# A change to a kernel

A Trainium2 kernel in raw Bass. Each change is traced through the code before it is run; then its result is given, and at the end why.

## The inputs

From the reference program:

~~~python
D_MODEL = 1024
BATCH = 1
SEQ = 256
DEPTH = 1
GRID_W = 64
CTX_LEN = 256
NH_M = 4
DQK_M = D_MODEL // 8
DV_M = D_MODEL // 4
MLSTM_CHUNK = 128
NH_D = 8
DH_D = D_MODEL // 16
Q_BLOCK = 128
ROPE_BASE = 10000.0
N_EXPERTS = 32
TOP_K = 4
D_FF = D_MODEL
SWIGLU_LIMIT = 7.0
SWIGLU_ALPHA = 1.702
EXPERT_BLOCK = 128
NORM_EPS = 1e-6
SPLIT_SIZES = (NH_M * DQK_M, NH_M * DQK_M, NH_M * DV_M, 4 * NH_M, NH_M * DV_M,
               NH_D * 2 * DH_D, NH_D * 2 * DH_D, NH_D * 2 * DH_D, D_MODEL, D_MODEL)
IN_COLS = sum(SPLIT_SIZES)
DEPTH_2 = 2
N_META = 16
BLOCK = 128
PAD = BLOCK - N_META
D_RNN = D_MODEL
LRU_BLOCKS = 8
LRU_BS = D_RNN // LRU_BLOCKS
LRU_C = 8.0
CONV_A = 4
N_Q_HEADS = 16
N_KV_HEADS = 2
HEAD_DIM = 64
Q_PER_KV = N_Q_HEADS // N_KV_HEADS
WINDOW = 128
Q_DIM = N_Q_HEADS * HEAD_DIM
KV_DIM = N_KV_HEADS * HEAD_DIM
EVEN_IN = 2 * D_RNN + Q_DIM + 2 * KV_DIM
EVEN_MIX = D_RNN + Q_DIM
D_SSM = 2 * D_MODEL
SSD_HEADDIM = 64
SSD_HEADS = D_SSM // SSD_HEADDIM
def setup_inputs(seed=0):
    out = dict(first_inputs(seed))
    for name, value in second_inputs(seed + 1).items():
        if name != "x":
            out[name + "_2"] = value
    return out
def setup_inputs(seed=0):
    import zlib
    import numpy as np
    out = dict(_drawn_inputs(seed))
    spreads = {}
    factors = {'mlstm_norm_g': 15.088,
     'diff_norm_g': 9.536,
     'router_b': 3.156,
     'exp_b1': 8.0,
     'exp_b2': 37.553,
     'l0_lru_b_a_2': 40.372,
     'l0_lru_b_x_2': 8.0,
     'l0_ffn_conv_b_2': 5.439,
     'l1_ssm_conv_b_2': 7.747,
     'l1_ffn_conv_b_2': 8.0,
     'norm2_g': 2.673}
    for name, (base, spread) in spreads.items():
        noise = np.random.default_rng([zlib.crc32(name.encode()), seed]).standard_normal(out[name].shape)
        drawn = base * np.exp(spread * noise) if base else spread * noise
        out[name] = jnp.asarray(drawn.astype(out[name].dtype))
    for name, factor in factors.items():
        out[name] = (out[name] * factor).astype(out[name].dtype)
    return out
~~~

## The kernel

This version passes the check below. Parts that the changes do not touch are left out, as marked.

~~~python
import math
from contextlib import ExitStack
import concourse.bass as bass
from concourse import mybir
import numpy as np
F32 = mybir.dt.float32
I32 = mybir.dt.int32
U32 = mybir.dt.uint32
ALU = mybir.AluOpType
ACT = mybir.ActivationFunctionType
AX_X = mybir.AxisListType.X
P = 128
D = 1024
KT = D // P
# ... lines 15 to 26 left out
CHUNK, QUAD = 8, 4
CHUNKS, QUADS = GROUPS // CHUNK, GROUPS // QUAD
# ... lines 29 to 40 left out
ITEMS, STARTS = [], []
# ... lines 42 to 49 left out
ITEM_OF = {g: n for n, (_, gs, _, _) in enumerate(ITEMS) for g in gs}
# ... lines 51 to 59 left out
def quad_due(n):
    done = [q for q in range(QUADS) if ITEM_OF[q * QUAD + QUAD - 1] == n - 2]
# ... lines 62 to 78 left out
L = META + T
# ... lines 80 to 82 left out
FT = FF2 // P
DS = 2 * D
ST = DS // P
# ... lines 86 to 91 left out
R = 6
UW = 2048
NL = 2
def layout(items):
    at, out = 0, {}
# ... lines 97 to 116 left out
        at, n = CONST[name]
# ... lines 118 to 173 left out
def pack_params(i):
    out = np.zeros((P, NPARAM), np.float32)
    def put(name, value):
        at, n = PARAM[name]
        out[:, at:at + n] = np.asarray(value).reshape(-1, n)
    both = np.stack([i["c"][0], i["c_ctx"]])
# ... lines 180 to 201 left out
    for n in (0, 1):
        put(f"f{n}_pre", columns(i[f"l{n}_ffn_pre_norm_2"]))
        put(f"f{n}_post", columns(i[f"l{n}_ffn_post_norm_2"]))
        put(f"f{n}_cw", columns(i[f"l{n}_ffn_conv_w_2"]).reshape(P, 3, 2, FT).transpose(0, 1, 3, 2))
        put(f"f{n}_cb", columns(i[f"l{n}_ffn_conv_b_2"]).reshape(P, 2, FT).transpose(0, 2, 1))
# ... lines 207 to 215 left out
def units(w):
    k, n = w.shape
    return w.reshape(k // P, P, n // 256, 256).transpose(2, 1, 0, 3).reshape(n // 256, P, -1)
def deep_units(w, parts):
# ... lines 220 to 225 stand in the diff
def tokens(x):
    return x.reshape(-1, KT, P).transpose(2, 1, 0)
def lay_out(i):
# ... lines 229 to 232 left out
    swap = np.arange(D).reshape(2, 8, HD).transpose(1, 0, 2).reshape(-1)
    w0 = np.concatenate([w0[:, D:2 * D], w0[:, :D], w0[:, 3 * D:], w0[:, 2 * D:3 * D][:, swap]], axis=1)
    wo0 = np.concatenate([i["l0_w_out_2"][:D], i["l0_w_out_2"][D:][swap]], axis=0)
    w1 = i["l1_w_in_2"]
    merge = [units(i["w_branch_a"][0]), units(i["w_branch_b"][0])]
    out = {
        "xT": tokens(i["x"][0]), "ctxT": tokens(i["ctx"][0]), "metaT": tokens(i["meta_tokens_2"]),
        "params": pack_params(i), "consts": constants(),
        "w_ada": i["ada_w"][0].reshape(KT, P, 3, UW).transpose(2, 0, 1, 3).reshape(24, P, UW),
        "w_proj": np.concatenate([units(a) for a in (q, k, v, o, dq, dk, dv)]),
        "w_gates": gates.reshape(KT, P, 16).transpose(1, 0, 2),
        "w_merge": np.concatenate([units(ga), units(gb), np.stack(merge, axis=1).reshape(8, P, -1)]),
        "w_out": units(i["w_out"][0]),
        "w_router": i["router_w"][0].reshape(KT, P, NE).transpose(1, 0, 2),
        "w_e1": i["exp_w1"][0].reshape(NE, KT, P, 2, 4, 2 * P).transpose(0, 1, 2, 4, 3, 5).reshape(NE, KT, P, -1),
        "w_e2": i["exp_w2"][0].reshape(NE, 4, 2, P, D).transpose(0, 1, 3, 2, 4).reshape(NE, 4, P, -1),
        "b1rows": i["exp_b1"][0], "b2rows": i["exp_b2"][0],
        "w_l0": units(w0),
        "w_lru": np.stack([i["l0_lru_w_a_2"], i["l0_lru_w_x_2"]]).transpose(2, 0, 1, 3),
        "w_l0o": deep_units(wo0, 1),
        "w_l1": units(w1[:, :3 * DS]),
        "w_dt": w1[:, 3 * DS:].reshape(KT, P, SH).transpose(1, 0, 2),
        "w_l1o": deep_units(i["l1_w_out_2"], 1),
# ... lines 256 to 268 stand in the diff
    def __call__(self, ins):
        ins.then_inc(self.sem, 1)
        self.n += 1
        self.eng.wait_ge(self.sem, self.n)
class LoopChain:
    def __init__(self, eng, sem, i, per):
        self.eng, self.sem, self.i, self.per, self.n = eng, sem, i, per, 0
# ... lines 276 to 279 left out
    def end(self):
        assert self.n == self.per, self.n
class Count:
    def __init__(self):
        self.unit = self.tile = self.out = self.norm = 0
def program(nc, dram, out):
    with ExitStack() as ctx:
        def sb(name, shape, dt=F32):
            return ctx.enter_context(nc.sbuf_tensor(name, shape, dt))
        sems = {}
        def sem(name):
            if name not in sems:
                sems[name] = ctx.enter_context(nc.semaphore(name))
            return sems[name]
        ring = sb("ring", [P, R, UW])
# ... lines 295 to 298 left out
        arena = sb("arena", [P, ARENA])
        small = sb("small", [P, 512])
        bank = ctx.enter_context(nc.psum_tensor("bank", [P, 8, 512], F32))
# ... lines 302 to 304 left out
        def take(*shape, at=None):
            n = int(np.prod(shape))
            a = Place.at if at is None else at
            if at is None:
                Place.at += n
            Place.top = max(Place.top, a + n)
            assert a + n <= ARENA, (a + n, ARENA)
            v = arena[:, a:a + n]
            if len(shape) == 2:
                v = v.rearrange("p (a b) -> p a b", a=shape[0])
            if len(shape) == 3:
                v = v.rearrange("p (a b c) -> p a b c", a=shape[0], b=shape[1])
            return v
        def prm(name, a=0, n=1):
            at = PARAM[name][0] + a
            return par[:, at:at + n]
        def cst(name, a=0, n=None):
            at, size = CONST[name]
            return con[:, at + a:at + a + (size if n is None else n)]
        ident, ones = cst("ident"), cst("ones")
        def units_of(name, first, last):
            return [(dram[name][n], UW) for n in range(first, last)]
# ... lines 327 to 329 left out
            if i % 2 == 0:
                stream += units_of("w_merge", i // 2, i // 2 + 1)
# ... lines 332 to 339 stand in the diff
        late = 11264
        ES = len(spare) + R + 1
        order, released, used = [], [], 0
        for n in range(NI + 1):
            if n < NI:
                e, groups, first, last = ITEMS[n]
                if first:
# ... lines 347 to 351 left out
            if n > 0:
                e, groups, first, last = ITEMS[n - 1]
                if first:
# ... lines 355 to 362 left out
        for n, unit in enumerate(order):
# ... lines 364 to 372 left out
        def slot_filled(pe, at):
            u = at.unit
            pe.wait_ge(sem(f"filled{u % R}"), 16 * (u // R + 1))
# ... lines 376 to 382 left out
        def tile_out(eng, at, last_in_unit):
            if last_in_unit:
                at.unit += 1
                eng.wait_ge(sem("unit_used"), at.unit)
# ... lines 387 to 402 left out
        def project(pe, at, n_units, rhs, n, first=None, behind=None, a=0):
            for unit in range(n_units):
                s = slot_filled(pe, at)
                for c in range(2):
                    o = out_bank(pe, at)
                    for k in range(KT):
                        if unit == 0 and c == 0 and first is not None:
                            first(k)
                        mm = pe.matmul(o[:, a:n], ring[:, s, k * 256 + c * P:k * 256 + (c + 1) * P], rhs(k),
                                       start=(k == 0), stop=(k == KT - 1))
                    mm.then_inc(sem("tile_done") if c == 0 else sem("unit_used"), 1)
# ... lines 414 to 419 stand in the diff
                for t in range(tiles):
                    o = out_bank(pe, at)
                    for k in range(KT):
                        mm = pe.matmul(o[:, 0:256], lhs(k, t), ring[:, s, k * 256:(k + 1) * 256],
                                       start=(k == 0), stop=(k == KT - 1))
                    mm.then_inc(sem("tile_done") if t < tiles - 1 else sem("unit_used"), 1)
                    if behind is not None:
                        behind(unit * tiles + t)
                at.unit += 1
        def project_deep(pe, at, parts, kt, rhs, n, outs=KT, first=None, done=None, a=0):
            for out in range(outs):
                o = out_bank(pe, at)
                for part in range(parts):
                    s = slot_filled(pe, at)
                    for k in range(kt):
                        if out == 0 and first is not None:
                            first(part * kt + k)
                        mm = pe.matmul(o[:, a:n], ring[:, s, k * P:(k + 1) * P], rhs(part * kt + k),
                                       start=(part == 0 and k == 0), stop=(part == parts - 1 and k == kt - 1))
                    mm.then_inc(sem("unit_used"), 1)
                    at.unit += 1
                if done is not None:
                    done(out)
        def x_turns(u):
            return (2 * u - 2, 2 * u - 1) if 1 <= u <= 6 else ()
        NB_NORM = 5
        def norm_squares(act, src, dst, tiles=KT):
            for k in range(tiles):
                act.activation(dst(k), src(k), ACT.Square).then_inc(sem("squares"), 1)
        def norm_sums(pe, at, sq, n, tiles=KT):
            for k in range(tiles):
                pe.wait_ge(sem("squares"), at.norm + k + 1)
                mm = pe.matmul(bank[:, NB_NORM, 0:n], ones, sq(k), start=(k == 0), stop=(k == tiles - 1))
            at.norm += tiles
            mm.then_inc(sem("norm_sum"), 1)
        def norm_root(act, at, dst, n, width, a=0):
            at.norm += 1
            act.wait_ge(sem("norm_sum"), at.norm)
            act.activation(dst, bank[:, NB_NORM, a:n], ACT.Sqrt, bias=cst("eps"), scale=1.0 / width)\
               .then_inc(sem("norm_root"), 1)
        def norm_inverse(dve, at, chain, rs):
            at.norm += 1
            dve.wait_ge(sem("norm_root"), at.norm)
# ... lines 463 to 551 left out
        Place.at = 30720
# ... lines 553 to 570 left out
        assert Place.at <= ARENA
        rs2 = small[:, 0:T]
        pgT = small[:, T:2 * T]
        order_i = sb("order_i", [P, NE], I32)
        topi = sb("topi", [P, TT, 8], U32)
        most_i = sb("most_i", [P, 1], I32)
# ... lines 577 to 582 stand in the diff
        ga = take(KT, L)
        xr = take(KT, L + 3)
        xc = take(KT, L)
# ... lines 586 to 588 left out
        q0 = take(KT, T)
# ... lines 590 to 595 left out
        th = sqb
        Place.at = second
        up = take(2, 2, L + 2)
# ... lines 599 to 604 stand in the diff
        xt = take(3, DS)
        dtr = take(L)
        csr = take(L)
# ... lines 608 to 610 left out
        strips = Place.at
# ... lines 612 to 617 left out
        assert strips + 4 * (2 * L + 3) <= strips + (2 + DECAYS) * SEG[2]
# ... lines 619 to 640 left out
        def _(sp):
            def fill(n, src, width):
                if n >= R:
                    sp.wait_ge(sem("unit_used"), n - R + 1)
                sp.dma_start(ring[:, n % R, 0:width], src).then_inc(sem(f"filled{n % R}"), 16)
# ... lines 646 to 652 left out
            for n, (at, j) in enumerate(order):
# ... lines 654 to 664 left out
                else:
                    sp.wait_ge(sem("unit_used"), MOE0 - (MOE0 - 1 - (s - len(spare))) % R)
# ... lines 667 to 671 left out
            with sp.If(most > 0):
                sp.wait_ge(sem("w2_item"), NI)
                sp.nop().then_inc(sem("more_used"), R)
                with sp.Fori(0, MORE) as b:
                    with sp.Fori(0, NE) as r:
                        e = sp.value_load(order_i[0:1, bass.ds(r, 1)], min_val=0, max_val=NE - 1)
                        for j in range(EU):
                            sp.wait_ge(sem("more_used"), (b * NE + r) * EU + (j + 1))
                            name, c = ("w_e1", j) if j < KT else ("w_e2", j - KT)
                            sp.dma_start(ring[:, j % R, :], dram[name][bass.ds(e, 1), c, :, :].rearrange("a p n -> (a p) n"))\
                              .then_inc(sem(f"expert_filled{j % R}"), 16)
                sp.wait_ge(sem("more_used"), R + MORE * NE * EU)
# ... lines 684 to 697 left out
        def _(act):
# ... lines 699 to 701 left out
            act.activation(cact[:, :, :], prm("c", 0, 16).unsqueeze(2).to_broadcast([P, 16, 16]), ACT.Silu).then_inc(sem("c_ready"), 1)
            act.wait_ge(sem("x_loaded"), 32)
            for k in range(KT):
                act.activation(sq.rearrange("p a (b c) -> p (a b) c", c=512)[:, k, 0:T], xT[:, k, :], ACT.Square)
                act.activation(sq.rearrange("p a (b c) -> p (a b) c", c=512)[:, k, T:2 * T], ctxT[:, k, :],
                               ACT.Square).then_inc(sem("squares"), 1)
            act.wait_ge(sem("ones_loaded"), 16)
            norm_root(act, at, rs, 512, D)
            act.wait_ge(sem("unit_used"), KT)
# ... lines 711 to 754 left out
            for i in range(8):
# ... lines 756 to 762 left out
                if i == 3:
                    act.wait_ge(sem("unit_used"), at.unit)
# ... lines 765 to 817 left out
            def sqrt_table():
                act.activation(lamc[:, 6:7], cst("eps"), ACT.Sqrt)
            act.activation(fin_w[:, :], fin_w2[:, :], ACT.Sqrt)
            act.wait_ge(sem("merged"), 1)
            for k in range(KT):
                tile_taken(act, at, k % 2 == 1)
                act.activation(sq2[:, k, :], xT[:, k, :], ACT.Square)
                act.activation(u2T[:, k, :], xT[:, k, :], ACT.Copy, scale=A2[:, k:k + 1]).then_inc(sem("squares"), 1)
            at.norm += 1
            act.wait_ge(sem("norm_sum"), at.norm)
            act.activation(rsc[:, :], bank[:, NB_NORM, 0:TT], ACT.Sqrt, bias=cst("eps"), scale=1.0 / D)\
               .then_inc(sem("norm_root"), 1)
# ... lines 830 to 917 left out
            with act.If(most > 0):
                more_barrier(act, 1)
                with act.Fori(0, MORE) as b:
                    with act.Fori(0, NE) as r:
# ... lines 922 to 930 left out
                        act.wait_ge(sem("more_used"), i * EU + (R + KT))
# ... lines 932 to 936 left out
                        act.wait_ge(sem("more_used"), i * EU + (R + EU))
# ... lines 938 to 948 left out
            def first_tiles():
                for k in range(KT):
                    act.wait_ge(sem("x2_ready"), k + 1)
                    act.activation(ym[:, k, META:], xT[:, k, :], ACT.Copy, scale=fin_g[:, k:k + 1]).then_inc(sem("ug_ready"), 1)
                    act.activation(sqb[:, k, META:], xT[:, k, :], ACT.Square, scale=fin_w[:, k:k + 1]).then_inc(sem("squares"), 1)
                at.h += KT
                at.norm += 1
                act.wait_ge(sem("norm_sum"), at.norm)
                act.activation(rsb[:, 0:META], bank[:, NB_NORM, 0:META], ACT.Sqrt, bias=cst("eps"), scale=1.0 / D)
                act.activation(rsb[:, META:], bank[:, NB_NORM, META:L], ACT.Sqrt, bias=cst("eps2"), scale=1.0 / D)\
                   .then_inc(sem("norm_root"), 1)
                at.norm += 1
                act.wait_ge(sem("norm_sum"), at.norm)
                act.activation(rs2, bank[:, 4, 0:T], ACT.Sqrt, bias=cst("eps"), scale=1.0 / D).then_inc(sem("norm_root"), 1)
            def pre_tiles(g, a=0):
                for k in range(KT):
                    act.wait_ge(sem("h_ready"), at.h + k + 1)
                    act.activation(ym[:, k, a:], hT[:, k, a:], ACT.Copy, scale=prm(g, k)).then_inc(sem("ug_ready"), 1)
                    act.activation(sqb[:, k, a:], hT[:, k, a:], ACT.Square).then_inc(sem("squares"), 1)
                at.h += KT
                norm_root(act, at, rsb[:, a:], L, D, a)
            def result_tiles(parts, g, a=0):
                sqrt_table()
                for k in range(KT):
                    for _ in range(parts - 1):
                        at.unit += 1
                    o, free = tile_out(act, at, True)
# ... lines 976 to 981 stand in the diff
                    if j >= 2:
                        act.wait_ge(sem("ffn_conv"), at.ffn + j - 1)
# ... lines 984 to 989 left out
                    if j >= 1:
                        ffn_gelu(j - 1, a2)
                ffn_gelu(FT - 1, a2)
                at.ffn += FT
            def ffn_gelu(j, a):
                act.wait_ge(sem("ffn_conv"), at.ffn + j + 1)
# ... lines 996 to 1042 left out
            def swa_exp(i):
# ... lines 1044 to 1049 left out
                act.activation(ssk[:, b, 0:n], snm[:, b, 0:n], ACT.Exp, bias=prm("sinks", i)).then_inc(sem("swa_exp"), 1)
# ... lines 1051 to 1067 left out
            for j in range(10):
# ... lines 1069 to 1071 left out
                if j < 8:
                    o, free = tile_out(act, at, j % 2 == 1)
                    act.activation(q0[:, j, 0:T], o[:, 0:T], ACT.Copy)
# ... lines 1075 to 1078 left out
                    swa_result(j - 2)
                if j >= 1:
                    swa_copy(2 * j - 1)
# ... lines 1082 to 1088 stand in the diff
                act.activation(zs[:, n, LATE:], zs[:, n, LATE:], ACT.Silu)
            act.wait_ge(sem("dt_step"), 2)
            act.activation(acl[0:SH, 0:1], prm("a_log")[0:SH, :], ACT.Exp)
            chain(act.activation(dt1[0:SH, :], dtr[0:SH, :], ACT.Abs))
            act.activation(dt1[0:SH, :], dt1[0:SH, :], ACT.Exp, scale=-1.0).then_inc(sem("dt_step"), 1)
            for n in range(2, ST):
                o, free = tile_out(act, at, n % 2 == 1)
                act.activation(zs[:, n, LATE:], o[:, LATE:L], ACT.Silu).then_inc(free, 1)
# ... lines 1097 to 1119 left out
            def ssm_square(n):
                act.wait_ge(sem("ssm_gated"), n + 1)
                act.activation(xb[:, n, LATE:], zs[:, n, LATE:], ACT.Square).then_inc(sem("squares"), 1)
# ... lines 1123 to 1133 left out
            sqrt_table()
            for n in range(ST - 3, ST):
                ssm_square(n)
            act.wait_ge(sem("group_step"), 1)
            act.activation(rs8g[:, LATE:], bank[:, 1, LATE:L], ACT.Sqrt, bias=cst("eps"), scale=1.0 / (DS // SG))\
# ... lines 1139 to 1145 stand in the diff
            chain = Chain(dve, sem("dve_chain"))
            dve.wait_ge(sem("par_loaded"), 16)
            norm_inverse(dve, at, chain, rs)
            def modulation(g, b):
# ... lines 1150 to 1152 left out
                bias = prm("ada_b", 16 * g, 16).rearrange("p (q c) -> p q c", q=4)
# ... lines 1154 to 1157 left out
            for j in range(2):
                chain(dve.scalar_tensor_tensor(out=A1[:, j, :], in0=mod[:, 8:16, j], scalar=1.0,
                                               in1=prm("norm1_g", 0, 8), op0=ALU.add, op1=ALU.mult))
# ... lines 1161 to 1251 left out
            dve.wait_ge(sem("squares"), 2 * KT)
# ... lines 1253 to 1394 left out
            step = Steps()
# ... lines 1396 to 1481 left out
            chain(dve.tensor_tensor(ym[:, :, 0:META], meta, prm("l0_pre", 0, 8).unsqueeze(2).to_broadcast([P, KT, META]), ALU.mult))
            chain(dve.tensor_tensor(sqb[:, :, 0:META], meta, meta, ALU.mult))
# ... lines 1484 to 1488 left out
            def scaled_tile(dst, last_in_unit, a):
                o, free = tile_out(dve, at, last_in_unit)
                dve.tensor_tensor(dst, o[:, a:L], rsb[:, a:], ALU.mult).then_inc(free, 1)
            def pre_norm(dst, a=0, a0=0):
                norm_inverse(dve, at, chain, rsb[:, a:])
                scaled_tile(dst(0), False, max(a, a0))
                for k in range(KT):
# ... lines 1496 to 1505 stand in the diff
                        dve.tensor_tensor(hT[:, k - 1, a:], hT[:, k - 1, a:], ym[:, k - 1, a:], ALU.add)\
                           .then_inc(sem("h_ready"), 1)
                at.post += KT
            def conv(dst, src, w, b, taps, last, a=0):
                chain(dve.tensor_scalar(dst, src[:, a:L], w(0), b, ALU.mult, ALU.add))
                for k in range(1, taps):
                    ins = dve.scalar_tensor_tensor(out=dst, in0=src[:, a + k:k + L], scalar=w(k), in1=dst,
                                                   op0=ALU.mult, op1=ALU.add)
                    if k < taps - 1 or last is None:
# ... lines 1515 to 1520 stand in the diff
                pre_norm(lambda c: up[:, 0, c, 2 + a:], a)
                def gated(j):
                    dve.wait_ge(sem("ffn_gelu"), at.ffn + j + 1)
                    dve.tensor_tensor(actF[:, j, a2:], gl[:, j % 2, a2:], cv[:, j % 2, 1, a2:], ALU.mult)\
                       .then_inc(sem("ffn_act"), 1)
                for j in range(FT):
                    for c in range(2):
# ... lines 1528 to 1532 left out
                        i = 2 * j + c
                        conv(cv[:, j % 2, c, a2:], up[:, j % 2, c, :], lambda k: prm(f"f{n}_cw", k * 44 + i),
# ... lines 1535 to 1542 stand in the diff
            chain(dve.memset(xr[:, :, 0:3], 0.0))
            pre_norm(lambda c: xr[:, c, 3:])
            for n in range(8):
# ... lines 1546 to 1550 left out
                conv(xc[:, n, :], xr[:, n, :], lambda k: prm("lru_cw", k * 8 + n), prm("lru_cb", n), 4, sem("xc_ready"))
# ... lines 1552 to 1555 left out
            chain(dve.tensor_scalar(lru2[:, :], prm("lru_lam", 0, 8), -1.0, 0.0, ALU.mult, ALU.max))
# ... lines 1557 to 1610 left out
            for k in range(KT):
                dve.scalar_tensor_tensor(out=xT[:, k, :], in0=xT[:, k, :], scalar=prm("final_g", k),
                                         in1=rs2, op0=ALU.mult, op1=ALU.mult).then_inc(sem("h_ready"), 1)
# ... lines 1614 to 1622 stand in the diff
            dve.wait_ge(sem("dt_step"), 1)
            dve.tensor_scalar(dtr[0:SH, :], bank[0:SH, 4, 0:L], prm("dt_bias")[0:SH, :], None, ALU.add)\
               .then_inc(sem("dt_step"), 1)
# ... lines 1626 to 1633 left out
            dve.tensor_tensor(diag[0:SH, :, :], csr[0:SH, T:L].unsqueeze(1).to_broadcast([SH, SH, META]),
                              ident[0:SH, 0:SH].unsqueeze(2).to_broadcast([SH, SH, META]), ALU.mult)\
# ... lines 1636 to 1669 left out
            def ssm_clamp(h):
# ... lines 1671 to 1673 left out
                dve.tensor_tensor(dec[:, h % DECAYS, 0:288].rearrange("p (a b) -> p a b", a=2),
                                  bank[:, ROW_BANKS[h % 4], 0:288].rearrange("p (a b) -> p a b", a=2),
                                  csp[:, :, h:h + 1].to_broadcast([P, 2, 144]), ALU.min).then_inc(sem("ssm_clamped"), 1)
# ... lines 1677 to 1699 left out
            ssm_result(ST - 1)
            dve.wait_ge(sem("group_step"), 2)
            dve.reciprocal(rs8g[:, LATE:], rs8g[:, LATE:]).then_inc(sem("group_step"), 1)
            for n in range(ST):
                g = n // 2
                dve.wait_ge(sem("group_spread"), g + 1)
                dve.scalar_tensor_tensor(out=zs[:, n, LATE:], in0=zs[:, n, LATE:], scalar=prm("gnorm", n),
                                         in1=bank[:, g % 6, LATE:L], op0=ALU.mult, op1=ALU.mult).then_inc(sem("zs_ready"), 1)
            for k in range(KT):
# ... lines 1709 to 1717 stand in the diff
            pool.dma_start(wg[:, :, :], dram["w_gates"]).then_inc(sem("con_loaded"), 16)
            pool.dma_start(con[:, FIRST:], dram["consts"][:, FIRST:]).then_inc(sem("con_loaded"), 16)
            pool.dma_start(wr[:, :, :], dram["w_router"]).then_inc(sem("con_loaded"), 16)
# ... lines 1721 to 1728 left out
            pool.wait_ge(sem("norm_root"), 2)
# ... lines 1730 to 1736 left out
                pool.tensor_tensor(xc[:, n, :], xc[:, n, :], ig[:, n, :], ALU.mult).then_inc(sem("lru_gated"), 1)
            for n in range(8):
# ... lines 1739 to 1758 stand in the diff
            def ada_unit(k, b):
                s = slot_filled(pe, at)
                for q in range(4):
                    mm = pe.matmul(bank[q * 32:(q + 1) * 32, b, :],
                                   cact[:, 2 * k:2 * k + 2, :],
                                   ring[:, s, q * 512:(q + 1) * 512], start=(k == 0), stop=(k == KT - 1))
                mm.then_inc(sem("unit_used"), 1)
                at.unit += 1
# ... lines 1767 to 1771 left out
            squares = sq.rearrange("p a (b c) -> p (a b) c", c=512)
            for n in range(KT):
# ... lines 1774 to 1776 left out
                for k in (2 * n - 4, 2 * n - 3) if 2 <= n <= 5 else ():
                    pe.wait_ge(sem("squares"), k + 1)
                    mm = pe.matmul(bank[:, NB_NORM, :], ones, squares[:, k, :], start=(k == 0), stop=(k == KT - 1))
                if n == 5:
                    mm.then_inc(sem("norm_sum"), 1)
# ... lines 1782 to 1790 left out
            project(pe, at, 2, u_lat, T, first=lambda k: pe.wait_ge(sem("u_ready"), k + 1))
# ... lines 1792 to 1835 left out
            def gate_tile(n):
# ... lines 1837 to 1844 left out
                mm.then_inc(sem("tile_done") if n % 2 == 0 else sem("unit_used"), 1)
# ... lines 1846 to 1875 left out
            for k in range(KT):
                pe.wait_ge(sem("squares"), at.norm + k + 1)
# ... lines 1878 to 1886 left out
            pe.matmul(bank[:, 4, 0:2], ones, lamc[:, 0:2], start=True, stop=True).then_inc(sem("lambda_step"), 1)
# ... lines 1888 to 1920 left out
            for k in range(KT):
                pe.wait_ge(sem("squares"), at.norm + k + 1)
# ... lines 1923 to 1932 left out
            for p in range(4):
                project(pe, at, 1, lambda k: aout[:, k, :], T)
                project(pe, at, 1, lambda k: bout[:, k, :], T, first=lambda k: pe.wait_ge(sem("bout_normed"), k + 1))
            pe.wait_ge(sem("merged"), 1)
            def x_routed(k):
                pe.wait_ge(sem("squares"), at.norm + k + 1)
# ... lines 1939 to 1941 left out
                if k == KT - 1:
                    mm.then_inc(sem("norm_sum"), 1)
# ... lines 1944 to 1956 left out
            pe.wait_ge(sem("norm_root"), 2)
# ... lines 1958 to 2033 left out
            def unit(e, j, first):
# ... lines 2035 to 2038 left out
            def w1_step(n, k):
                e, groups, first, last = ITEMS[n]
# ... lines 2041 to 2056 left out
            def w2(n):
                e, groups, first, last = ITEMS[n]
# ... lines 2059 to 2135 left out
            with pe.If(most > 0):
                more_barrier(pe, 1)
                with pe.Fori(0, MORE) as b:
                    with pe.Fori(0, NE) as r:
                        i = b * NE + r
                        def more_unit(j):
                            pe.wait_ge(sem(f"expert_filled{j % R}"), i * (16 * (EU // R)) + 16 * (fills[j % R] + j // R + 1))
# ... lines 2143 to 2187 left out
            at.unit = TAIL0
            def ub_k(k):
                return ub[:, k, :]
            def ub_first(k):
                pe.wait_ge(sem("ub_ready"), at.ub + k + 1)
            def row_sum(k):
                pe.wait_ge(sem("squares"), at.norm + k + 1)
                a = at.a
                mm = pe.matmul(bank[:, NB_NORM, a:L], ones, sqb[:, k, a:], start=(k == 0), stop=(k == KT - 1))
# ... lines 2197 to 2211 stand in the diff
                    pe.wait_ge(sem("ug_ready"), at.ub + k + 1)
                    if k >= 2:
                        row_sum(k - 2)
                s = slot_filled(pe, at)
                for c in range(2):
                    o = out_bank(pe, at)
                    for k in range(KT):
                        if c == 0:
                            unscaled(k)
                        mm = pe.matmul(o[:, a:L], ring[:, s, k * 256 + c * P:k * 256 + (c + 1) * P], ym[:, k, a:],
                                       start=(k == 0), stop=(k == KT - 1))
                    mm.then_inc(sem("tile_done") if c == 0 else sem("unit_used"), 1)
# ... lines 2224 to 2226 left out
                at.unit += 1
            def ffn(a=0, a2=0):
                pre_unit(a)
                project(pe, at, FT - 1, lambda k: ub[:, k, a:], L, first=ub_first, a=a)
# ... lines 2231 to 2239 stand in the diff
                    pe.wait_ge(sem("lru_gate_read"), n - 1)
                b = 2 * (n % 2)
# ... lines 2242 to 2246 left out
            for k in range(KT):
                mm = pe.matmul(bank[:, 4, 0:T], fin_inv[:, k:k + 1].to_broadcast([P, P]), sqb[:, k, META:],
                               start=(k == 0), stop=(k == KT - 1))
            mm.then_inc(sem("norm_sum"), 1)
            pe.wait_ge(sem("lru_loaded"), 16)
            project(pe, at, 3, ub_k, L, first=ub_first, behind=lambda c: lru_gates(c - 1) if c >= 1 else None)
            at.ub += KT
# ... lines 2254 to 2264 left out
            mm.then_inc(sem("unit_used"), 1)
            at.unit += 1
            def q_tile(j):
# ... lines 2268 to 2272 left out
                mm.then_inc(sem("tile_done") if j % 2 == 0 else sem("unit_used"), 1)
# ... lines 2274 to 2342 left out
            pe.matmul(bank[0:META, 3, :], ones[0:SH, 0:META], diag[0:SH, :, :], start=True, stop=True).then_inc(sem("dt_step"), 1)
# ... lines 2344 to 2390 left out
            def group_sum(n):
                pe.wait_ge(sem("squares"), at.norm + n + 1)
# ... lines 2393 to 2439 left out
        chain(dve.scalar_tensor_tensor(out=q, in0=q, scalar=1.0 / n, in1=e, op0=ALU.add, op1=ALU.mult))
    chain(dve.scalar_tensor_tensor(out=q, in0=q, scalar=1.0, in1=s, op0=ALU.add, op1=ALU.mult))
# ... lines 2442 to 2454 left out
~~~

## The check

Each version is built for the chip and then run in the instruction-level simulator with its race detector on. The run must end, and the outputs must be finite and agree with the reference within bounds. A version can fail by a data race, a semaphore race, a deadlock, NaN or inf, wrong values, a read of memory that it has not written, or a refusal by the build. The simulator fills memory that was never written with NaN and refuses most reads of bytes that still belong to an earlier tile.

## Change 1, to the kernel above

~~~diff
--- before.py
+++ after.py
@@ -220,6 +220,10 @@
     k, n = w.shape
     kt = k // P // parts
     return w.reshape(parts, kt, P, n // P, P).transpose(3, 0, 2, 1, 4).reshape(n // P * parts, P, kt * P)
+def pair_units(w):
+    k, n = w.shape
+    blocks = w.reshape(k // (2 * P), 2, P, n // (2 * P), 2, P).transpose(3, 4, 1, 2, 0, 5).reshape(n // (2 * P), 2, 2, P, -1)
+    return np.stack([blocks[:, 1, 0], blocks[:, 0, 0], blocks[:, 0, 1], blocks[:, 1, 1]], axis=1).reshape(n // (2 * P) * 4, P, -1)
 def interleave(w):
     k, n = w.shape
     return w.reshape(k, 2, n // 256, P).transpose(0, 2, 1, 3).reshape(k, n)
@@ -256,13 +260,15 @@
     }
     for n in (0, 1):
         out[f"w_up{n}"] = units(interleave(i[f"l{n}_ffn_w_up_2"]))
-        out[f"w_down{n}"] = deep_units(i[f"l{n}_ffn_w_down_2"], 2)
+        out[f"w_down{n}"] = pair_units(i[f"l{n}_ffn_w_down_2"])
     return {name: np.ascontiguousarray(a) for name, a in out.items()}
 ARENA = 31744
 LATE, LAST = META - 2, META
 LAST_PHASE = 5
 DECAYS = 6
 MERGE0 = (56, 48, 80)
+PAIRS = FT // 2
+SEVEN_BANKS = ((0, 1, 2), (3, 4, 6))
 class Chain:
     def __init__(self, eng, sem):
         self.eng, self.sem, self.n = eng, sem, 0
@@ -332,8 +338,9 @@
         stream += units_of("w_merge", 4, 16) + units_of("w_out", 0, 4)
         MOE0 = len(stream)
         EU = 12
-        tail = []
+        tail, first_unit = [], {}
         for name in ("w_l0", "w_l0o", "w_up0", "w_down0", "w_l1", "w_l1o", "w_up1", "w_down1"):
+            first_unit[name] = MOE0 + len(tail)
             tail += [(dram[name][n], dram[name].shape[2]) for n in range(dram[name].shape[0])]
         TAIL0 = MOE0
         spare = [9216, 15360, 17408, 19456, 21504, 26624, 28672]
@@ -414,6 +421,58 @@
                     if behind is not None:
                         behind(2 * unit + c)
                 at.unit += 1
+        def weight_sum(n, i):
+            w = even[:, i, :] if n % 2 == 0 else odd1 if i == 0 else odd[:, i - 1, :]
+            return w.rearrange("p (q m) -> p q m", m=P)
+        def ring_block(s):
+            return ring[:, s, 0:PAIRS * P].rearrange("p (q m) -> p q m", m=P)
+        def halves(x, j, l, a):
+            h = (L - a) // 2
+            return x.rearrange("p (q j) t -> p q j t", j=2)[:, :, j, a + l * h:a + (l + 1) * h]
+        def project_pairs(pe, at, a, act0, sum0):
+            h = (L - a) // 2
+            b11, b21, b22 = halves(actF, 0, 0, a), halves(actF, 1, 0, a), halves(actF, 1, 1, a)
+            for o in range(KT // 2):
+                n = at.pair
+                low, mid, high = SEVEN_BANKS[n % 2]
+                a11, a12, a22 = [ring_block((at.unit + i) % R) for i in (1, 2, 3)]
+                def filled(i):
+                    pe.wait_ge(sem(f"filled{(at.unit + i) % R}"), 16 * ((at.unit + i) // R + 1))
+                def product(b, part, w, x, qs, act=None):
+                    for q in qs:
+                        if act is not None:
+                            pe.wait_ge(sem("ffn_act"), act0 + 2 * q + act)
+                        mm = pe.matmul(bank[:, b, part * h:(part + 1) * h], w[:, q, :], x[:, q, 0:h],
+                                       start=(q == 0), stop=(q == PAIRS - 1))
+                    return mm
+                every, rest = range(PAIRS), range(PAIRS)
+                if n >= 2:
+                    pe.wait_ge(sem("pair_step"), 2 * n - 2)
+                filled(1)
+                if o == 0:
+                    rest = range(PAIRS - 1, PAIRS)
+                    product(low, 0, a11, b11, range(PAIRS - 1), 1)
+                    pe.wait_ge(sem("down_sums"), 4 * n + 2)
+                    pe.wait_ge(sem("act_sums"), sum0 + PAIRS // 2)
+                    product(mid, 1, weight_sum(n, 0), asum[:, 0], range(PAIRS - 1))
+                    filled(3)
+                    product(high, 1, a22, asum[:, 3], range(PAIRS - 1))
+                pe.wait_ge(sem("down_sums"), 4 * n + 3)
+                product(low, 0, a11, b11, rest, 1 if o == 0 else None).then_inc(sem("unit_used"), 1)
+                filled(2)
+                product(low, 1, a12, b21, every, 2 if o == 0 else None).then_inc(sem("unit_used"), 1)
+                pe.wait_ge(sem("down_sums"), 4 * n + 4)
+                if o == 0:
+                    pe.wait_ge(sem("act_sums"), sum0 + PAIRS // 2 + 1)
+                product(low, 2, weight_sum(n, 1), asum[:, 1], every[0:1]).then_inc(sem("unit_used"), 1)
+                product(low, 2, weight_sum(n, 1), asum[:, 1], every[1:]).then_inc(sem("pair_banks"), 1)
+                product(mid, 1, weight_sum(n, 0), asum[:, 0], rest)
+                product(mid, 0, weight_sum(n, 2), asum[:, 2], every).then_inc(sem("pair_banks"), 1)
+                filled(3)
+                product(high, 1, a22, asum[:, 3], rest)
+                product(high, 0, weight_sum(n, 3), b22, every).then_inc(sem("unit_used"), 1)
+                at.unit += 4
+                at.pair += 1
         def project_tokens(pe, at, n_units, lhs, tiles, behind=None):
             for unit in range(n_units):
                 s = slot_filled(pe, at)
@@ -577,6 +636,7 @@
         Place.at = 0
         ub = take(KT, L)
         sqb = take(KT, L)
+        ym_at = Place.at
         ym = take(KT, L)
         rsb = take(L)
         second = Place.at
@@ -599,6 +659,11 @@
         cv = take(2, 2, L)
         gl = take(2, L)
         actF = take(FT, L)
+        asum = take(4, PAIRS, L // 2)
+        even = take(4, PAIRS * P)
+        odd = take(3, PAIRS * P)
+        odd1 = take(PAIRS * P, at=second)
+        assert PAIRS * P <= 2 * 2 * (L + 2) + 2 * 2 * L
         Place.at = second
         zs = take(ST, L)
         xb = take(CT, L)
@@ -976,6 +1041,22 @@
                     act.activation(sqb[:, k, a:], o[:, a:L], ACT.Square).then_inc(sem("squares"), 1)
                     act.activation(ym[:, k, a:], o[:, a:L], ACT.Copy, scale=prm(g, k)).then_inc(free, 1)
                 norm_root(act, at, rsb[:, a:], L, D, a)
+            at.pair = 0
+            def pair_tiles(a):
+                h = (L - a) // 2
+                for o in range(KT // 2):
+                    low = SEVEN_BANKS[at.pair % 2][0]
+                    act.wait_ge(sem("pair_banks"), 2 * at.pair + 1)
+                    act.activation(ym[:, 2 * o, a:].rearrange("p (l t) -> p l t", l=2),
+                                   bank[:, low, 0:h].unsqueeze(1).to_broadcast([P, 2, h]), ACT.Copy).then_inc(sem("pair_step"), 1)
+                    if o == 0:
+                        sqrt_table()
+                    at.pair += 1
+                    act.wait_ge(sem("pair_step"), 2 * at.pair)
+                    for k in (2 * o, 2 * o + 1):
+                        act.activation(sqb[:, k, a:], ym[:, k, a:], ACT.Square).then_inc(sem("squares"), 1)
+                at.unit += 2 * KT
+                norm_root(act, at, rsb[:, a:], L, D, a)
             def ffn(n, a=0, a2=0):
                 pre_tiles(f"f{n}_pre", a)
                 for j in range(FT):
@@ -1082,7 +1163,7 @@
             swa_result(8)
             result_tiles(1, "l0_post")
             ffn(0)
-            result_tiles(2, "f0_post")
+            pair_tiles(0)
             pre_tiles("l1_pre")
             for n in range(2):
                 tile_taken(act, at, n == 1)
@@ -1139,7 +1220,7 @@
                .then_inc(sem("group_step"), 1)
             result_tiles(1, "l1_post", LATE)
             ffn(1, LATE, LAST)
-            result_tiles(2, "f1_post", LAST)
+            pair_tiles(LAST)
         @block.vector
         def _(dve):
             at = Count()
@@ -1496,10 +1577,13 @@
                     dve.tensor_tensor(ub[:, k, a:], ym[:, k, a:], rsb[:, a:], ALU.mult).then_inc(sem("ub_ready"), 1)
                 scaled_tile(dst(1), True, max(a, a0))
             at.post = 0
-            def post_norm(a=0):
+            def post_norm(a=0, g=None):
                 norm_inverse(dve, at, chain, rsb[:, a:])
                 for k in range(KT + 1):
-                    if k < KT:
+                    if k < KT and g is not None:
+                        dve.scalar_tensor_tensor(out=ym[:, k, a:], in0=ym[:, k, a:], scalar=prm(g, k), in1=rsb[:, a:],
+                                                 op0=ALU.mult, op1=ALU.mult).then_inc(sem("post_scaled"), 1)
+                    elif k < KT:
                         dve.tensor_tensor(ym[:, k, a:], ym[:, k, a:], rsb[:, a:], ALU.mult).then_inc(sem("post_scaled"), 1)
                     if k > 0:
                         dve.wait_ge(sem("post_scaled"), at.post + k)
@@ -1515,6 +1599,53 @@
                         chain(ins)
                     else:
                         ins.then_inc(last, 1)
+            at.pair = at.sums = 0
+            def act_sums(q0, q1, a):
+                h = (L - a) // 2
+                b11, b12, b21, b22 = [halves(actF, j, l, a)[:, q0:q1] for j in range(2) for l in range(2)]
+                t1, t2, t3, t4 = [asum[:, i, q0:q1, 0:h] for i in range(4)]
+                dve.wait_ge(sem("ffn_act"), at.ffn + 2 * q1)
+                chain(dve.tensor_tensor(t1, b12, b11, ALU.subtract))
+                dve.tensor_tensor(t3, b22, b12, ALU.subtract)
+                chain(dve.tensor_tensor(t2, b22, t1, ALU.subtract))
+                dve.tensor_tensor(t4, b21, t2, ALU.subtract).then_inc(sem("act_sums"), 1)
+            def down_sum(n, unit, i):
+                a21, a11, a12, a22 = [ring_block((unit + c) % R) for c in range(4)]
+                for c in ((0, 1), (3,), (), (2,))[i]:
+                    dve.wait_ge(sem(f"filled{(unit + c) % R}"), 16 * ((unit + c) // R + 1))
+                if i >= 2:
+                    dve.wait_ge(sem("down_sums"), 4 * n + i)
+                if i == 0:
+                    ins = dve.tensor_tensor(weight_sum(n, 2), a11, a21, ALU.subtract)
+                elif i == 1:
+                    ins = dve.tensor_tensor(weight_sum(n, 0), a21, a22, ALU.add)
+                elif i == 2:
+                    ins = dve.tensor_tensor(weight_sum(n, 1), weight_sum(n, 0), a11, ALU.subtract)
+                else:
+                    ins = dve.tensor_tensor(weight_sum(n, 3), a12, weight_sum(n, 1), ALU.subtract)
+                ins.then_inc(sem("down_sums"), 1)
+            def pair_tiles(a):
+                h = (L - a) // 2
+                for o in range(KT // 2):
+                    n, at.pair = at.pair, at.pair + 1
+                    low, mid, high = SEVEN_BANKS[n % 2]
+                    v = ym[:, 2 * o:2 * o + 2, a:].rearrange("p c (l t) -> p c l t", l=2)
+                    start = ym_at + 2 * o * L + a + h
+                    inner = arena[:, start:start + 2 * (L - h)].rearrange("p (x t) -> p x t", x=2)[:, :, 0:h]
+                    if o < KT // 2 - 1:
+                        down_sum(n + 1, at.unit + 4, 0)
+                    dve.wait_ge(sem("pair_step"), 2 * n + 1)
+                    chain(dve.tensor_tensor(v[:, 0], v[:, 0], bank[:, low, h:3 * h].rearrange("p (x t) -> p x t", x=2), ALU.add))
+                    if o < KT // 2 - 1:
+                        for i in (1, 2, 3):
+                            down_sum(n + 1, at.unit + 4, i)
+                    dve.wait_ge(sem("pair_banks"), 2 * n + 2)
+                    chain(dve.tensor_tensor(v[:, 1, 0], v[:, 0, 1], bank[:, mid, 0:h], ALU.add))
+                    chain(dve.tensor_tensor(v[:, :, 1], inner, bank[:, mid, h:2 * h].unsqueeze(1).to_broadcast([P, 2, h]), ALU.add))
+                    at.unit += 4
+                    dve.wait_ge(sem("unit_used"), at.unit)
+                    dve.tensor_tensor(inner, inner, bank[:, high, 0:2 * h].rearrange("p (x t) -> p x t", x=2), ALU.add)\
+                       .then_inc(sem("pair_step"), 1)
             def ffn(n, a=0, a2=0):
                 at0 = at.out
                 chain(dve.memset(up[:, :, :, 0:2], 0.0))
@@ -1535,8 +1666,20 @@
                              prm(f"f{n}_cb", i), 3, sem("ffn_conv") if c == 1 else None, a2)
                     if j >= 1:
                         gated(j - 1)
+                    if j >= 4 and j % 4 == 0:
+                        act_sums(j // 2 - 2, j // 2, a2)
+                    down = first_unit[f"w_down{n}"]
+                    if j == FT - 4:
+                        down_sum(at.pair, down, 0)
+                    if j == FT - 2:
+                        down_sum(at.pair, down, 1)
+                    if j == FT - 1:
+                        down_sum(at.pair, down, 2)
                 gated(FT - 1)
+                act_sums(PAIRS - 1, PAIRS, a2)
+                down_sum(at.pair, down, 3)
                 at.ffn += FT
+                pair_tiles(a2)
             at.ffn = 0
             at.unit = TAIL0
             at0 = at.out
@@ -1614,9 +1757,7 @@
             dve.wait_ge(sem("h_ready"), KT)
             post_norm()
             ffn(0)
-            at.unit += 2 * KT
-            at.out += KT
-            post_norm()
+            post_norm(0, "f0_post")
             chain(dve.memset(xp[:, :, 0:3], 0.0))
             chain(dve.memset(csr[:, :], 0.0))
             pre_norm(lambda c: zs[:, c, LATE:], 0, LATE)
@@ -1709,9 +1850,7 @@
                 tile_skip(at, True)
             post_norm(LATE)
             ffn(1, LATE, LAST)
-            at.unit += 2 * KT
-            at.out += KT
-            post_norm(LAST)
+            post_norm(LAST, "f1_post")
         @block.gpsimd
         def _(pool):
             pool.wait_ge(sem("unit_used"), 4)
@@ -1739,20 +1878,22 @@
                 pool.wait_ge(sem("lru_scanned"), n + 1)
                 pool.wait_ge(sem("lru_gelu"), n + 1)
                 pool.tensor_tensor(mix[:, n, :], ga[:, n, :], ig[:, n, :], ALU.mult).then_inc(sem("lru_mixed"), 1)
-            def add_squares(step, done, a=0):
-                for k in range(1, KT - 1):
+            def add_squares(added, done, a=0, direct=1):
+                for k in range(1, KT - direct):
                     pool.wait_ge(sem("squares"), done + k + 1)
                     pool.tensor_tensor(sqb[:, 0, a:], sqb[:, 0, a:], sqb[:, k, a:], ALU.add).then_inc(sem("square_part"), 1)
-                    pool.wait_ge(sem("square_part"), (KT - 2) * step + k)
+                    added += 1
+                    pool.wait_ge(sem("square_part"), added)
                 pool.nop().then_inc(sem("square_sum"), 1)
-            add_squares(0, 5 * KT)
-            add_squares(1, 7 * KT)
+                return added
+            added = add_squares(0, 5 * KT)
+            added = add_squares(added, 7 * KT, 0, 2)
             phase(pool, 5)
             for n in range(ST):
                 pool.wait_ge(sem("ssm_y_read"), n + 1)
                 pool.tensor_tensor(zs[:, n, LATE:], zs[:, n, LATE:], xb[:, n, LATE:], ALU.mult).then_inc(sem("ssm_gated"), 1)
-            add_squares(2, 9 * KT + ST, LATE)
-            add_squares(3, 11 * KT + ST, LAST)
+            added = add_squares(added, 9 * KT + ST, LATE)
+            add_squares(added, 11 * KT + ST, LAST, 2)
         @block.tensor
         def _(pe):
             at = Count()
@@ -2197,15 +2338,16 @@
                 if k == KT - 1:
                     mm.then_inc(sem("norm_sum"), 1)
                     at.norm += KT
-            def result_sum(out):
+            def result_sum(out, direct=1):
                 if out == KT - 1:
                     a = at.a
                     at.post += 1
                     pe.wait_ge(sem("square_sum"), at.post)
                     pe.matmul(bank[:, NB_NORM, a:L], ones, sqb[:, 0, a:], start=True, stop=False)
-                    pe.wait_ge(sem("squares"), at.norm + KT)
-                    pe.matmul(bank[:, NB_NORM, a:L], ones, sqb[:, KT - 1, a:], start=False, stop=True)\
-                      .then_inc(sem("norm_sum"), 1)
+                    for k in range(KT - direct, KT):
+                        pe.wait_ge(sem("squares"), at.norm + k + 1)
+                        mm = pe.matmul(bank[:, NB_NORM, a:L], ones, sqb[:, k, a:], start=False, stop=(k == KT - 1))
+                    mm.then_inc(sem("norm_sum"), 1)
                     at.norm += KT
             def pre_unit(a=0):
                 def unscaled(k):
@@ -2231,9 +2373,10 @@
                 at.ub += KT
                 at.ffn += FT
                 at.a = a2
-                project_deep(pe, at, 2, FT // 2, lambda k: actF[:, k, a2:], L, done=result_sum, a=a2,
-                             first=lambda k: pe.wait_ge(sem("ffn_act"), at.ffn - FT + k + 1))
-            at.ub = at.ffn = at.a = at.post = 0
+                project_pairs(pe, at, a2, at.ffn - FT, at.sums)
+                at.sums += PAIRS // 2 + 1
+                result_sum(KT - 1, 2)
+            at.ub = at.ffn = at.a = at.post = at.pair = at.sums = 0
             def lru_gates(n):
                 pe.wait_ge(sem("xc_ready"), n + 1)
                 if n >= 2:
~~~

### Trace

1. The hunks, in order.
- `pair_units` and `w_down*`: same DRAM bytes, four blocks per pair of output tiles. Adds `PAIRS`, `SEVEN_BANKS`.
- `first_unit`: start unit of each tail weight.
- `weight_sum`, `ring_block`, `halves`, `project_pairs`: PE reads `ring`, `actF`, `asum`, `even/odd/odd1`; writes banks 0,1,2 or 3,4,6. Semaphores `pair_step`, `pair_banks`, `down_sums`, `act_sums`, `unit_used`.
- Arena: `ym_at`, `asum`, `even`, `odd`, `odd1`.
- ACT `pair_tiles` replaces `result_tiles(2, ...)`.
- DVE `post_norm` takes `g`; adds `act_sums`, `down_sum`, `pair_tiles`; drops `at.unit += 2 * KT; at.out += KT`.
- Pool `add_squares` gets a running count and `direct`; PE `result_sum` gets `direct`.

2. Layout. FT = 22 (`k * 44 + i`), PAIRS = 11, L = 272. `blocks[:, i, j]` is output half i, input half j. The stack gives a21, a11, a12, a22, 16 units of width 1408, as many as `deep_units(.., 2)` gave. Row k is (2q+j)P+p, and `halves` picks tile 2q+j: they match.

3. Algebra. Sums: index 2 is a11-a21, 0 is a21+a22, 1 is S1-a11, 3 is a12-S2. t1=b12-b11, t3=b22-b12, t2=b22-t1, t4=b21-t2. Products: low holds P1=a11b11, P2=a12b21, P6=S2t2; mid holds P7=S3t3, P5=S1t1; high holds P3=S4b22, P4=a22t4. DVE: v00=P1+P2, v01=P1+P6, v10=v01+P7, then v01+=P5, v11=v10+P5, and finally v01+=P3, v10+=P4. This is Winograd's form with t4 negated, so P4 is added. Right.

4. Does `inner` hit v01 and v10? It starts at `ym_at + 2*o*L + a + h` with step L-h. v10 lies at 2oL+L+a, distance L-h. Right for a=0 (h=136) and a=16 (h=128); the slice end 2oL+L+2a+h stays under 2oL+2L. In the P5 add, c=0 is exactly in place; c=1 reads v10 and writes v11. No shifted overlap. Each add has one PSUM and one SBUF input.

5. PSUM groups. 3h = 408 columns fit 512. At o=0, low part 0, mid part 1 and high part 1 stay open together, in three different banks. Each is closed (`rest`, q=10) before another part of its bank starts. The Trainium skill's PSUM page says a first matmul clears the bits of a whole bank but not data, so finished parts survive. `every[0:1]` then `every[1:]` is one group with start at q=0 only.

6. Is `unit_used` still in unit order? SP refills unit u+6 at `unit_used` ≥ u+1. Inc 1 follows `down_sums` 4n+3, so DVE has finished a21. Inc 2 sits on P2, after P1; DVE's a11 read ended by sum 3. Inc 3 follows 4n+4, so a12 is finished on both engines. Inc 4 is on the last product, after P4's read of a22. All four are safe.

7. Can the ring deadlock? At j=18 sum 0 needs down+1, so `unit_used` ≥ down-4: up units 0..17, all behind the tile at j=18. At j=20 sum 1 needs down+3, so up units 0..19 finished; likewise behind. In `pair_tiles`, sum 0 of n+1 needs unit+5, thus `unit_used` ≥ unit, already true. Sum 1 needs unit+7, two incs of the current pair; PE reaches these with the current sums alone. No cycle.

8. Activation sums. Calls at j=4,8,12,16,20 cover q 0..9, then q=10: six increments. PE waits for 5 before q<10 and 6 before the end; `at.sums += 6`. The wait for `2 * q1` at j=4 is 4, reached by gated(3). P1 at q waits 2q+1, P2 2q+2: right tiles. t3 has no increment of its own, but t4 follows it and a chained t2 in between; the PSUM page of the Trainium skill states the Vector queue is strict FIFO.

9. `pair_step` has two incrementers. ACT posts 2n+1, then waits 2n+2 before its next post; DVE waits 2n+1 before posting 2n+2. Strict alternation: no ambiguous wait. PE's `2 * n - 2` means pairs through n-2 are read, freeing the same bank set; n=4 waits 6, n=7 waits 12.

10. Bank conflicts inside a pair. ACT reads low after P6 finishes, DVE reads low after ACT, mid after `pair_banks` 2n+2, high after four incs. PE meanwhile writes high or the other set. No overlap.

11. Banks at the entry: could n=0 overwrite unread up tiles? `out_bank` is left out. But `lru_gates` uses `b = 2 * (n % 2)` beside `project`, which points to output tiles outside 0..3. Pair 0 touches 0,1,2 only; pair 1's writes to 3,4,6 follow `down_sums` 7, which DVE issues after reading every up tile. The printed lines show no collision, though bank rotation is unseen.

12. Weight-sum reuse. `down_sum(n+1, ..)` overwrites the set of n-1, whose matmuls DVE saw finish via `unit_used`. `odd1` covers `up` and 312 columns of `cv`; it is first written during pair 0, after `act_sums` waited for ffn_act 22. gelu and gate reads are finished.

13. Space: ub, sqb, ym 6528, rsb 272, so second = 6800. up 1096, cv 1088, gl 544, actF 5984 reach 15512; asum 5984, even 5632, odd 4224 reach 31352 of 31744 words, 1568 bytes per partition left. It passes the assertion. The takes from `Place.at = 30720` overlap the last 632 words; their names are left out, so their lifetimes cannot be judged.

14. Norms. Squares are now of unscaled `ym`, after pair_step 2(n+1); `g` is applied by DVE in `post_norm`. Same result as scaling on ACT. Pool folds k=1..5 with direct=2, PE adds 6 and 7; `square_part` totals 6, 11, 17, 22. Squares stay 8 per result.

15. Counters. ACT adds 16 units, DVE 4×4, PE 4×4. No engine advances output tiles for this stage: `project_pairs` skips `out_bank`, ACT skips `tile_out`, DVE drops `at.out += KT`. Consistent. `norm_inverse` and PE `at.norm` counts are unchanged.

16. Forecast: no fault follows from the printed lines. The riskiest new access is DVE reading ring slots that SP refills; it is closed by `pe.wait_ge(sem("down_sums"), 4 * n + 3)` before the first `unit_used` increment and `4 * n + 4` before the third. What remains open is the unseen arena region above 30720 and the bank rotation. A pass is expected.

Verdict before the run: it passes the check (chance of passing: 81 in 100).

### Result

The version passed the check. It also gave the right result on a Trainium2 chip.

## Why change 1 passed

A near version failed with a data race:

~~~text
PsumBankConflict: PSUM bank conflict (core 0): DVE READ(bank) and the earlier PE WRITE(bank) both use PSUM bank 5, partitions 0-31, and nothing orders them: the earlier instruction is PE instruction #6635 and engine DVE is only synchronized with PE instructions through #6634.
Prior Instruction I-18621 :  PE Matmult wait:S[square_sum]>=2 out=[dt.float32@bank_set+2560:[[4096, 128], [1, 272]]] in=[dt.float32@arena_set+2176:[[31744, 128], [1, 272]], dt.float32@con_set+128:[[3670, 128], [1, 128]]] start_tensor_calc=True stop_tensor_calc=False tile_size=(128, 128) tile_position=(0, 0) 
[cut]
~~~

From that version to this one:

~~~diff
--- before.py
+++ after.py
@@ -269,5 +269,5 @@
 MERGE0 = (56, 48, 80)
 PAIRS = FT // 2
-SEVEN_BANKS = ((0, 1, 2), (3, 4, 5))
+SEVEN_BANKS = ((0, 1, 2), (3, 4, 6))
 class Chain:
     def __init__(self, eng, sem):
~~~

The place most easily broken is bank 5. It is `NB_NORM`, and `result_sum` writes it as soon as `pe.wait_ge(sem("square_sum"), at.post)` passes.

With `direct=2`, Pool folds only k=1 to 5, so `square_sum` needs pairs 0 to 2. Nothing makes PE wait until DVE has read pair 3's banks. Pair 3 is odd and uses `SEVEN_BANKS[1]`. The final version's `(3, 4, 6)` keeps `high` off bank 5, and that tuple is the only difference.

In the near version `high` was 5. The message prints the PE matmul with `wait:S[square_sum]>=2`, writing `bank_set+2560` (5 × 512 words) with start set: the first norm matmul after the first ffn. The DVE read is likely the last add of `pair_tiles` at n=3, `bank[:, high, 0:2 * h]`. DVE's wait on `unit_used` reaches only #6634, likely pair 3's last product; #6635 comes after it.

The rule is in the message and in the Trainium skill's PSUM page: two engines on one bank and quadrant must be ordered. The page measures colliding reads as wrong on trn2; the near version on a chip is not run.

Bank 6 stays safe afterwards: the next `pre_unit` waits for `ug_ready`, which follows `h_ready`, posted by DVE after that read.

The trace in hindsight. The forecast was right. It rested on steps 5 to 12, but no step set `SEVEN_BANKS` against `NB_NORM`, the real risk.

Step 10 is false: "PE meanwhile writes high or the other set." While ACT and DVE read low, PE also writes mid. While DVE reads pair 3's high, PE may write bank 5 through `result_sum`. Its conclusion holds only because high is 6.

The counts in steps 8, 9, 13 and 14 recompute correctly: six `act_sums`; waits 6 and 12; 31352 of 31744 words; `square_part` 6, 11, 17, 22.

Steps 11 and 13 rested on left-out lines. The pass shows no conflict in this run over bank rotation or the words above 30720.

To carry over. When a change gives matmul results fixed PSUM banks, compare them with the bank of the next reduction, and check whether that reduction's waits cover the last reader, especially where the same change lets it start on fewer inputs.
